# A change to a kernel

A Trainium2 kernel in raw Bass. Each change is traced through the code before it is run; then its result is given, and at the end why.

## The inputs

From the reference program:

~~~python
D_MODEL = 1024
BATCH = 1
SEQ = 256
DEPTH = 2
PLE_DIM = 256
ROPE_THETA = 500000.0
NORM_EPS = 1e-6
Q_BLOCK = 128
DA_HEADS = 4
DA_DQK = 64
DA_DV = 2 * DA_DQK
DA_ROT = DA_DQK // 4
SSD_HEADS = 8
SSD_HEADDIM = 64
SSD_DINNER = SSD_HEADS * SSD_HEADDIM
SSD_GROUPS = 2
SSD_DSTATE = 128
SSD_CONV = 4
SSD_CHUNK = 128
SSD_CONV_DIM = SSD_DINNER + 2 * SSD_GROUPS * SSD_DSTATE
GLA_HEADS = 4
GLA_DK = 64
GLA_DV = 128
GLA_GATE_RANK = 16
GLA_GATE_NORMALIZER = 16.0
GLA_CHUNK = 64
DA_WIDTH = DA_HEADS * DA_DV
GLA_WIDTH = GLA_HEADS * GLA_DV
MIX_WIDTH = DA_WIDTH + SSD_DINNER + GLA_WIDTH
D_FF = -(-8 * D_MODEL // (3 * 256)) * 256
IN_SIZES = (
    DA_HEADS * 2 * DA_DQK,
    DA_HEADS * 2 * DA_DQK,
    DA_WIDTH,
    SSD_DINNER,
    SSD_CONV_DIM,
    SSD_HEADS,
    GLA_HEADS * GLA_DK,
    GLA_HEADS * GLA_DK,
    GLA_WIDTH,
    GLA_WIDTH,
    GLA_GATE_RANK,
)
IN_COLS = sum(IN_SIZES)
IN_SPLITS = tuple(int(v) for v in np.cumsum(IN_SIZES)[:-1])
DEPTH_2 = 1
def setup_inputs(seed=0):
    out = dict(first_inputs(seed))
    for name, value in second_inputs(seed + 1).items():
        if name != "x":
            out[name + "_2"] = value
    return out
def setup_inputs(seed=0):
    import zlib
    import numpy as np
    out = dict(_drawn_inputs(seed))
    spreads = {}
    factors = {'da_q_norm': 3.383,
     'da_k_norm': 4.221,
     'da_lambda_q1': 2.843,
     'da_sub_norm': 3.709,
     'ssd_norm': 2.718,
     'gla_b_gate': 5.251,
     'gla_norm': 3.696,
     'norm1_g_2': 3.499,
     'hg_lower_bounds_2': 3.283,
     'hg_norm_g_2': 5.91,
     'conv_b_2': 3.985,
     'lru_b_r_2': 8.0,
     'lru_b_i_2': 7.051,
     'norm2_g_2': 3.295,
     'b_group_2': 4.441,
     'b_router_2': 5.323,
     'final_g_2': 2.818}
    for name, (base, spread) in spreads.items():
        noise = np.random.default_rng([zlib.crc32(name.encode()), seed]).standard_normal(out[name].shape)
        drawn = base * np.exp(spread * noise) if base else spread * noise
        out[name] = __import__('jax').numpy.asarray(drawn.astype(out[name].dtype))
    for name, factor in factors.items():
        out[name] = (out[name] * factor).astype(out[name].dtype)
    return out
~~~

## The kernel

This version passes the check below. Parts that the changes do not touch are left out, as marked.

~~~python
import math
from contextlib import ExitStack
import concourse.bass as bass
from concourse import mybir
import numpy as np
F32 = mybir.dt.float32
I32 = mybir.dt.int32
ACT = mybir.ActivationFunctionType
ALU = mybir.AluOpType
AX = mybir.AxisListType
P = 128
D = 1024
KD = D // P
SEQ = 256
NT = SEQ // P
DEPTH = 2
# ... lines 17 to 23 left out
GLA_H, GLA_DK, GLA_DV, GLA_C, GLA_RANK = 4, 64, 128, 64, 16
# ... lines 25 to 29 left out
NM = 16
# ... lines 31 to 33 left out
NG, EPG = 4, 8
NE = NG * EPG
# ... lines 36 to 40 left out
LEVELS = [64, 32, 16, 8, 4, 2, 1]
# ... lines 42 to 52 left out
    + [tile for i in range(N_LEVELS) for tile in [(("lev", i), 2)] + [(("unit", u), 1) for u in UNITS_AFTER[i]]]
# ... lines 54 to 60 left out
    for layer in range(DEPTH):
# ... lines 62 to 69 left out
ROWS1 = 58
CP1 = dict(an=0, fn=8, cw=16, cb=48, gb=56)
CP2 = dict(n1=0, lb=8, cw=16, cb=48, br=56, bi=64, lam=72)
BC1 = dict(gq=(0, 64), gk=(64, 64), lq1=(128, 64), lk1=(192, 64), lq2=(256, 64), lk2=(320, 64),
           gsub=(384, 128), dtb=(512, 8), alog=(520, 8), dsk=(528, 8), ssdn=(536, 512), glan=(1048, 128))
# ... lines 75 to 125 left out
def program(nc, d, out):
# ... lines 127 to 139 left out
    with ExitStack() as ctx:
# ... lines 141 to 143 left out
        def sem(name):
            if name not in sems:
                sems[name] = ctx.enter_context(nc.semaphore(name))
            return sems[name]
        ring = sb("weights", [P, NB, SLOT])
        h = sb("h", [P, NT, D])
        hmeta = sb("h_meta", [P, D])
# ... lines 151 to 154 left out
        prow1 = mix[:, 0, 0:P]
        prow2 = mix[:, 0, P:2 * P]
        cp1 = sb("cp1", [P, DEPTH * ROWS1])
        cp2 = sb("cp2", [P, 80])
        gw2 = sb("gw2", [GLA_RANK, DEPTH, 256])
        wrt = sb("wrt", [P, KD, NG + NE])
        ident = sb("ident", [P, P])
        tri = sb("tri", [P, P])
# ... lines 163 to 165 left out
        lev = sb("lev", [P, 8, P])
        xi = sb("xi", [P, P], I32)
        xs_ = sb("xs_", [P, P], I32)
        xf = sb("xf", [P, P])
        pos = sb("pos", [P, NT], I32)
        posf = sb("posf", [P, NT])
        ang = sb("ang", [P, NT, 8])
        angk = sb("angk", [P, NT, 8])
        angi = sb("angi", [P, NT, 8], I32)
        cos = sb("cos", [P, NT, 8])
        passes = sb("passes", [P, 1], I32)
        place_i = sb("place_i", [P, SL], I32)
        sin = sb("sin", [P, NT, 8])
        frq = sb("frq", [P, 8])
        st1 = sb("st1", [P, 64])
        st2 = sb("st2", [P, 64])
        mhalf = sb("mhalf", [P, 64])
# ... lines 183 to 239 left out
        gb = c.take(KD, SEQ)
# ... lines 241 to 249 left out
        S = c.take(2, HG_H, P)
# ... lines 251 to 277 left out
        def bc1v(layer, name):
            o, n = BC1[name]
            return bc[:, layer * NBC1 + o:layer * NBC1 + o + n]
        def bc2v(name):
            o, n = BC2[name]
            return bc[:, o:o + n]
# ... lines 284 to 288 left out
            def next(self, name, by=1):
                self.seen[name] = self.seen.get(name, 0) + by
                return self.seen[name]
# ... lines 292 to 305 left out
        def _(sp):
# ... lines 307 to 356 left out
            sp.wait_ge(sem("xn_ready"), 2 * DEPTH + 3)
# ... lines 358 to 360 left out
        def _(g):
            n = Counts()
            g.memset(ident[:, :], 0.0).then_inc(sem("g_zero"), 1)
# ... lines 364 to 371 left out
            g.affine_select(out=ident[:, :], in_=ident[:, :], compare_op=ALU.not_equal, fill=1.0, base=0,
                            pattern=[[-1, P]], channel_multiplier=1).then_inc(sem("masks"), 1)
            g.affine_select(out=tri[:, :], in_=ones[:, :], compare_op=ALU.is_ge, fill=0.0, base=0,
                            pattern=[[1, P]], channel_multiplier=-1).then_inc(sem("masks"), 1)
            g.affine_select(out=tri64[:, :], in_=tri64[:, :], compare_op=ALU.is_ge, fill=0.0, base=0,
                            pattern=[[1, P]], channel_multiplier=-1).then_inc(sem("masks"), 1)
            g.affine_select(out=neg[:, :], in_=neg[:, :], compare_op=ALU.is_ge, fill=-1e30, base=0,
                            pattern=[[-1, P]], channel_multiplier=1).then_inc(sem("masks"), 1)
            g.iota(xi[:, :], pattern=[[1, P]], base=0, channel_multiplier=0).then_inc(sem("iotas"), 1)
            g.iota(xs_[:, :], pattern=[[0, P]], base=0, channel_multiplier=1).then_inc(sem("iotas"), 1)
            g.iota(place_i[:, :], pattern=[[1, SL]], base=0, channel_multiplier=0).then_inc(sem("iotas"), 1)
# ... lines 383 to 416 stand in the diff
            for layer in range(DEPTH):
                rsqrt(2)
                if layer:
                    g.wait_ge(sem("layer_done"), n.next("layer_done"))
                g.memset(kz[:, :, :], 0.0)
# ... lines 422 to 428 left out
                rsqrt(2)
                g.wait_ge(sem("ptm_free"), n.next("ptm_free"))
                g.dma_start(ptm[:, :, :], d["p"][layer, 0].rearrange("(t p) n -> p t n", p=P)).then_inc(sem("p_loaded"), 16)
            g.wait_ge(sem("layer_done"), n.next("layer_done"))
            for name, key in (("hgn", "hg_norm_g_2"), ("n2", "norm2_g_2"), ("bg", "b_group_2")):
                g.dma_start(bc2v(name), d[key][0].partition_broadcast(P)).then_inc(sem("bc2_loaded"), 16)
            g.dma_start(bc2v("fin"), d["final_g_2"].partition_broadcast(P)).then_inc(sem("bc2_loaded"), 16)
            g.dma_start(bc2v("brt"), d["b_router_2"][0].rearrange("g e -> (g e)").partition_broadcast(P)).then_inc(sem("bc2_loaded"), 16)
            g.memset(lx[:, :, 0:CONV - 1], 0.0).then_inc(sem("zeros"), 1)
            rsqrt(3)
            for i in range(len(LEVELS)):
                g.wait_ge(sem("w_ready"), n.next("w_ready"))
                if i:
                    g.wait_ge(psum_full(TILE["lev", i - 1] + 1), fills(TILE["lev", i - 1] + 1))
# ... lines 443 to 451 left out
        def _(pe):
# ... lines 453 to 476 left out
            def transposes(tile, src, cols, q=P):
                b = claim(tile)
                for j, at in enumerate(cols):
                    ins = nc.tensor.transpose(b[:, q * j:q * j + q], src[0:q, at:at + P], ident[0:q, 0:q])
# ... lines 481 to 503 left out
            pe.wait_ge(sem("rows_loaded"), 16 * 17)
            pe.wait_ge(sem("masks"), 4)
            for i, (src, r) in enumerate(((prow1, DEPTH * ROWS1), (prow2, 80))):
                b = claim(i)
                nc.tensor.transpose(b[:, 0:r], src[0:r, :], ident[0:r, 0:r]).then_inc(psum_full(i), 1)
            ch = 0
            for layer in range(DEPTH):
# ... lines 511 to 513 left out
                for i in range(4):
                    pe.wait_ge(psum_free(T("n1") + i), fills(T("n1") + i))
# ... lines 516 to 596 left out
                    pe.wait_ge(sem("bc_loaded"), 16 * 27)
# ... lines 598 to 733 left out
            for i in range(N_LEVELS):
# ... lines 735 to 740 left out
                for t in range(NT):
                    tile = TILE["lev", i] + t
# ... lines 743 to 768 left out
            for i, name in enumerate(("lr_r", "lr_i")):
# ... lines 770 to 795 left out
            pe.wait_ge(sem("merged_ready"), n.next("merged_ready"))
            ch = rows_out(TILE["wo2"], ch, KD, lambda k, t: mTt[:, k, P * t:P * t + P], True)
            pe.wait_ge(sem("xn_ready"), n.next("xn_ready"))
            norm_turns(TILE["m2"], xn)
            for i in range(4):
                pe.wait_ge(psum_free(TILE["m2"] + i), fills(TILE["m2"] + i))
            pe.wait_ge(sem("bc2_loaded"), 16 * 11)
            b = claim(TILE["rt"])
            for t in range(NT):
                for k in range(KD):
                    ins = mm(b[:, 64 * t:64 * t + NG + NE], xT[:, k, NM + P * t:NM + P * t + P], wrt[:, k, :], start=(k == 0), stop=(k == KD - 1))
            ins.then_inc(psum_full(TILE["rt"]), 1)
            assert ch == N_LOADS, (ch, N_LOADS)
            pe.wait_ge(sem("chosen_ready"), n.next("chosen_ready"))
            b = claim(TILE["rk"])
            mm(b[:, 0:NE], tri[:, :], chosen[:, 0, :], start=True, stop=True)
            mm(b[:, NE:2 * NE], tri[:, :], chosen[:, 1, :], start=True, stop=False)
# ... lines 813 to 823 left out
            def pair(n):
# ... lines 825 to 834 left out
                for t in range(NT):
                    ins = nc.tensor.transpose(psum[2][:, P * t:P * t + P], pickw[:, t, :], ident[:, :])
# ... lines 837 to 878 left out
        def _(act):
            n = Counts()
# ... lines 881 to 891 stand in the diff
                    for t in range(NT):
                        copy(tm[:, t, col:col + 512], T(name) + t, psum[(T(name) + t) % NPS][:, :], func)
                if layer:
                    act.wait_ge(sem("arena_free"), n.next("arena_free"))
                tokens("q", 0)
# ... lines 897 to 902 stand in the diff
                act.wait_ge(sem("conv_sum"), n.next("conv_sum"))
                act.activation(cx[:, :, :], cx[:, :, :], ACT.Silu).then_inc(sem("conv_ready"), 1)
# ... lines 905 to 907 left out
                act.activation(s8[:, 6:8, 0:8], s8[:, 6:8, 0:8], ACT.Exp, scale=-1.0).then_inc(sem("act_step"), 1)
                act.wait_ge(sem("act_step"), n.next("act_step"))
                act.activation(s8[:, 6:8, 0:8], s8[:, 6:8, 0:8], ACT.Ln, bias=1.0).then_inc(sem("softplus_ln"), 1)
                act.activation(s8[:, 8, 0:8], bc1v(layer, "alog"), ACT.Exp).then_inc(sem("softplus_ln"), 1)
# ... lines 912 to 930 left out
                act.activation(gtmp, gtmp, ACT.Exp, scale=-1.0).then_inc(sem("act_step"), 1)
# ... lines 932 to 937 left out
                act.activation(enb, gcum, ACT.Exp, scale=-1.0)
# ... lines 939 to 963 left out
            act.activation(kT, fT, ACT.Sigmoid, scale=-1.0).then_inc(sem("act_step"), 1)
# ... lines 965 to 988 left out
            for i in range(N_LEVELS):
                if i < len(LEVELS):
# ... lines 991 to 993 left out
                    act.activation(wlev, wlev, ACT.Exp, scale=-1.0).then_inc(sem("w_ready"), 1)
# ... lines 995 to 1007 left out
            act.activation(s8[:, 20, 0:8], s8[:, 20, 0:8], ACT.Exp, scale=-1.0).then_inc(sem("act_step"), 1)
# ... lines 1009 to 1011 left out
            act.activation(th, ra, ACT.Tanh, scale=-1.0).then_inc(sem("act_step"), 1)
# ... lines 1013 to 1015 left out
            act.activation(iu[:, :, NM:], iu[:, :, NM:], ACT.Tanh, scale=math.sqrt(2 / math.pi)).then_inc(sem("gelu_tanh"), 1)
# ... lines 1017 to 1037 left out
        def _(v):
            n = Counts()
            TT, TS, STT = nc.vector.tensor_tensor, nc.vector.tensor_scalar, nc.vector.scalar_tensor_tensor
            def bank(tile):
                return psum[tile % NPS]
            def rsqrt(cols, width):
                TS(st1[:, 0:cols], st1[:, 0:cols], 1.0 / width, EPS, ALU.mult, ALU.add).then_inc(sem("power_asked"), 1)
                v.wait_ge(sem("power_done"), n.next("power_done"))
            def norm_rows(layer_gain=None, gain_row=None, meta=False):
                for t in range(NT):
                    nc.vector.tensor_tensor_reduce(out=xn[:, t, :], in0=h[:, t, :], in1=h[:, t, :], scale=1.0, scalar=0.0,
                                                        op0=ALU.mult, op1=ALU.add, accum_out=st1[:, t:t + 1]).then_inc(sem("dve_step"), 1)
                    v.wait_ge(sem("dve_step"), n.next("dve_step"))
                if meta:
                    v.memset(st1[:, 2:3], 1.0).then_inc(sem("dve_step"), 1)
                    v.wait_ge(sem("dve_step"), n.next("dve_step"))
                    nc.vector.tensor_tensor_reduce(out=mflat[0:NM, 0:D], in0=hmeta[0:NM, :], in1=hmeta[0:NM, :], scale=1.0, scalar=0.0,
                                                        op0=ALU.mult, op1=ALU.add, accum_out=st1[0:NM, 2:3]).then_inc(sem("dve_step"), 1)
                    v.wait_ge(sem("dve_step"), n.next("dve_step"))
                rsqrt(3 if meta else 2, D)
                if meta:
                    TS(hmeta[0:NM, :], hmeta[0:NM, :], st2[0:NM, 2:3], None, ALU.mult).then_inc(sem("dve_step"), 1)
                    v.wait_ge(sem("dve_step"), n.next("dve_step"))
                for t in range(NT):
                    ins = TS(xn[:, t, :], h[:, t, :], st2[:, t:t + 1], None, ALU.mult)
                    if gain_row is not None:
                        ins.then_inc(sem("dve_step"), 1)
                        v.wait_ge(sem("dve_step"), n.next("dve_step"))
# ... lines 1066 to 1069 left out
                        ins.then_inc(sem("dve_step"), 1)
                        v.wait_ge(sem("dve_step"), n.next("dve_step"))
            def norm_evac(tile, gain):
                for t in range(NT):
                    for half in range(2):
# ... lines 1075 to 1080 left out
                        else:
                            TT(dst, src, gain[:, 4 * half:4 * half + 4].unsqueeze(2).to_broadcast([P, 4, P]), ALU.mult).then_inc(psum_free(k), 1)
            def add_rows(tile):
                for i in range(4):
                    k = tile + i
                    dst = h[:, i // 2, 512 * (i % 2):512 * (i % 2) + 512]
# ... lines 1087 to 1128 stand in the diff
            for layer in range(DEPTH):
                T = lambda name: TILE[name, layer]
# ... lines 1131 to 1136 stand in the diff
                qk = [tm[:, t, 0:1024].rearrange("p (h d) -> p h d", d=DQK) for t in range(NT)]
                for t in range(NT):
                    TT(xn[:, t, :], tm[:, t, 0:1024], tm[:, t, 0:1024], ALU.mult).then_inc(sem("dve_step"), 1)
                    v.wait_ge(sem("dve_step"), n.next("dve_step"))
                    nc.vector.reduce_sum(st1[:, 16 * t:16 * t + 16], xn[:, t, :].rearrange("p (h d) -> p h d", d=DQK), axis=AX.X).then_inc(sem("dve_step"), 1)
                    v.wait_ge(sem("dve_step"), n.next("dve_step"))
                rsqrt(32, DQK)
                for t in range(NT):
                    TT(qk[t], qk[t], st2[:, 16 * t:16 * t + 16].unsqueeze(2).to_broadcast([P, 16, DQK]), ALU.mult).then_inc(sem("dve_step"), 1)
                    v.wait_ge(sem("dve_step"), n.next("dve_step"))
                    for i, name in enumerate(("gq", "gk")):
                        TT(qk[t][:, 8 * i:8 * i + 8, :], qk[t][:, 8 * i:8 * i + 8, :],
                                bc1v(layer, name).unsqueeze(1).to_broadcast([P, 8, DQK]), ALU.mult).then_inc(sem("dve_step"), 1)
                        v.wait_ge(sem("dve_step"), n.next("dve_step"))
                    x1, x2 = qk[t][:, :, 0:8], qk[t][:, :, 8:16]
                    c_ = cos[:, t, :].unsqueeze(1).to_broadcast([P, 16, 8])
                    s_ = sin[:, t, :].unsqueeze(1).to_broadcast([P, 16, 8])
                    r = [xn[:, t, 128 * i:128 * i + 128].rearrange("p (h d) -> p h d", d=8) for i in range(4)]
                    TT(r[0], x1, c_, ALU.mult).then_inc(sem("dve_step"), 1)
                    v.wait_ge(sem("dve_step"), n.next("dve_step"))
                    TT(r[1], x2, s_, ALU.mult).then_inc(sem("dve_step"), 1)
                    v.wait_ge(sem("dve_step"), n.next("dve_step"))
                    TT(r[2], x2, c_, ALU.mult).then_inc(sem("dve_step"), 1)
                    v.wait_ge(sem("dve_step"), n.next("dve_step"))
                    TT(r[3], x1, s_, ALU.mult).then_inc(sem("dve_step"), 1)
                    v.wait_ge(sem("dve_step"), n.next("dve_step"))
                    TT(x1, r[0], r[1], ALU.subtract).then_inc(sem("dve_step"), 1)
                    v.wait_ge(sem("dve_step"), n.next("dve_step"))
# ... lines 1165 to 1169 left out
                        ins.then_inc(sem("dve_step"), 1)
                        v.wait_ge(sem("dve_step"), n.next("dve_step"))
# ... lines 1172 to 1179 left out
                for m in range(KD):
                    TS(cx[:, m, :], xbc[:, m, 0:SEQ], cpl[:, 16 + m:17 + m], cpl[:, 48 + m:49 + m], ALU.mult, ALU.add).then_inc(sem("dve_step"), 1)
                    v.wait_ge(sem("dve_step"), n.next("dve_step"))
                    for j in range(1, CONV):
                        STT(cx[:, m, :], xbc[:, m, j:j + SEQ], cpl[:, 16 + 8 * j + m:17 + 8 * j + m], cx[:, m, :], ALU.mult, ALU.add).then_inc(sem("dve_step"), 1)
                        v.wait_ge(sem("dve_step"), n.next("dve_step"))
# ... lines 1186 to 1188 left out
                dtb = bc1v(layer, "dtb").unsqueeze(1).to_broadcast([P, NT, 8])
                TT(dtr, dtr, dtb, ALU.add).then_inc(sem("dt_ready"), 1)
                v.wait_ge(sem("dt_ready"), n.next("dt_ready"))
                for i in range(2):
                    nc.vector.tensor_tensor_reduce(out=s8[:, 9:11, :].rearrange("p a b -> p (a b)"), in0=bc1v(layer, f"lq{i + 1}"),
                                                        in1=bc1v(layer, f"lk{i + 1}"), scale=1.0, scalar=0.0, op0=ALU.mult,
                                                        op1=ALU.add, accum_out=s8[:, 5, i:i + 1]).then_inc(sem("dve_step"), 1)
                    v.wait_ge(sem("dve_step"), n.next("dve_step"))
                v.sem_inc(sem("lam_dots"), 1)
                v.wait_ge(sem("lam_exp"), n.next("lam_exp"))
                lam = s8[:, 4, 2:3]
                TT(lam, s8[:, 4, 0:1], s8[:, 4, 1:2], ALU.subtract).then_inc(sem("dve_step"), 1)
                v.wait_ge(sem("dve_step"), n.next("dve_step"))
                TS(lam, lam, lambda_init(layer), None, ALU.add).then_inc(sem("dve_step"), 1)
                v.wait_ge(sem("dve_step"), n.next("dve_step"))
                v.wait_ge(sem("softplus_ln"), n.next("softplus_ln", 2))
                TS(dtr, dtr, 0.0, None, ALU.max).then_inc(sem("dve_step"), 1)
                v.wait_ge(sem("dve_step"), n.next("dve_step"))
                TT(dtr, dtr, s8[:, 6:8, 0:8], ALU.add).then_inc(sem("dve_step"), 1)
                v.wait_ge(sem("dve_step"), n.next("dve_step"))
                dA = s8[:, 2:4, 0:8]
                STT(dA, dtr, -1.0, s8[:, 8, 0:8].unsqueeze(1).to_broadcast([P, NT, 8]), ALU.mult, ALU.mult).then_inc(sem("dve_step"), 1)
                v.wait_ge(sem("dve_step"), n.next("dve_step"))
                v.sem_inc(sem("da_ready"), 1)
                for t in range(NT):
                    o = P * t
                    for i in range(4):
# ... lines 1216 to 1219 left out
                        if t:
                            TS(dst[:, :, 0:P], src[:, :, 0:P], DQK ** -0.5, None, ALU.mult).then_inc(sem("dve_step"), 1)
                            v.wait_ge(sem("dve_step"), n.next("dve_step"))
                        STT(dst[:, :, o:o + P], src[:, :, o:o + P], DQK ** -0.5,
                            neg[:, :].unsqueeze(1).to_broadcast([P, 2, P]), ALU.mult, ALU.add).then_inc(psum_free(k), 1)
                        v.wait_ge(psum_free(k), fills(k))
                    nc.vector.reduce_max(s8[:, 9, 0:8], sc[t], axis=AX.X).then_inc(sem("dve_step"), 1)
                    v.wait_ge(sem("dve_step"), n.next("dve_step"))
                    TT(sc[t], sc[t], s8[:, 9, 0:8].unsqueeze(2).to_broadcast([P, 8, o + P]), ALU.subtract).then_inc(sem("scores_ready"), 1)
# ... lines 1229 to 1237 left out
                for t in range(NT):
# ... lines 1239 to 1241 left out
                    nc.vector.reduce_sum(s8[:, 10, 0:8], s_, axis=AX.X).then_inc(sem("dve_step"), 1)
                    v.wait_ge(sem("dve_step"), n.next("dve_step"))
                    nc.vector.reciprocal(s8[:, 10, 0:8], s8[:, 10, 0:8]).then_inc(sem("dve_step"), 1)
                    v.wait_ge(sem("dve_step"), n.next("dve_step"))
                    TS(s8[:, 10, 4:8], s8[:, 10, 4:8], lam, None, ALU.mult).then_inc(sem("dve_step"), 1)
                    v.wait_ge(sem("dve_step"), n.next("dve_step"))
                    TT(s_, s_, s8[:, 10, 0:8].unsqueeze(2).to_broadcast([P, 8, nk]), ALU.mult).then_inc(sem("dve_step"), 1)
                    v.wait_ge(sem("dve_step"), n.next("dve_step"))
# ... lines 1250 to 1264 left out
                        TT(sq, dd, dd, ALU.mult).then_inc(sem("dve_step"), 1)
                        v.wait_ge(sem("dve_step"), n.next("dve_step"))
                        nc.vector.reduce_sum(st1[:, per * t:per * t + per], sq.rearrange("p (h d) -> p h d", d=width), axis=AX.X).then_inc(sem("dve_step"), 1)
                        v.wait_ge(sem("dve_step"), n.next("dve_step"))
# ... lines 1269 to 1271 left out
                        TT(dd, dd, st2[:, per * t:per * t + per].unsqueeze(2).to_broadcast([P, per, width]), ALU.mult).then_inc(sem("dve_step"), 1)
                        v.wait_ge(sem("dve_step"), n.next("dve_step"))
                        STT(dd, dd, factor, gain, ALU.mult, ALU.mult).then_inc(sem("dve_step"), 1)
                        v.wait_ge(sem("dve_step"), n.next("dve_step"))
                k = T("cumc")
                v.wait_ge(psum_full(k), fills(k))
                nc.vector.tensor_copy(s8[:, 11:13, 0:8], bank(k)[:, 0:32].rearrange("p (t e) -> p t e", t=2)[:, :, 0:8]).then_inc(sem("dve_step"), 1)
                v.wait_ge(sem("dve_step"), n.next("dve_step"))
# ... lines 1280 to 1290 left out
                                ins.then_inc(sem("dve_step"), 1)
                                v.wait_ge(sem("dve_step"), n.next("dve_step"))
# ... lines 1293 to 1302 left out
                    TT(xdt[:, t, :].rearrange("p (h d) -> p h d", d=SSD_P), x3, s8[:, t, 0:8].unsqueeze(2).to_broadcast([P, 8, SSD_P]), ALU.mult).then_inc(sem("dve_step"), 1)
                    v.wait_ge(sem("dve_step"), n.next("dve_step"))
                TT(xdte.rearrange("p a (b d) -> p (a b) d", d=SSD_P), xdt[:, 0, :].rearrange("p (h d) -> p h d", d=SSD_P),
                        s8[:, 13, 8:16].unsqueeze(2).to_broadcast([P, 8, SSD_P]), ALU.mult).then_inc(sem("dve_step"), 1)
                v.wait_ge(sem("dve_step"), n.next("dve_step"))
# ... lines 1308 to 1311 left out
                        TT(dd, dd, cbm[:, 2 * t + gg, :].unsqueeze(1).to_broadcast([P, 4, P]), ALU.mult).then_inc(sem("dve_step"), 1)
# ... lines 1313 to 1325 left out
                TS(gtmp, gtmp, 1.0 / 16.0, None, ALU.mult).then_inc(sem("dve_step"), 1)
# ... lines 1327 to 1334 left out
                TT(gtmp.rearrange("p j (c t) -> p (j c) t", t=GLA_C), c3[:, :, GLA_C - 1:GLA_C].to_broadcast([P, 8, GLA_C]), c3, ALU.subtract).then_inc(sem("dve_step"), 1)
                v.wait_ge(sem("dve_step"), n.next("dve_step"))
                v.sem_inc(sem("gcum_ready"), 1)
                for t in range(NT):
# ... lines 1339 to 1341 left out
                    TT(y3, x3, bc1v(layer, "dsk").unsqueeze(2).to_broadcast([P, 8, SSD_P]), ALU.mult).then_inc(sem("dve_step"), 1)
# ... lines 1343 to 1349 left out
                TT(xdt[:, 1, :].rearrange("p (h d) -> p h d", d=SSD_P), bank(k)[:, :].rearrange("p (h d) -> p h d", d=SSD_P),
                           s8[:, 14, 0:8].unsqueeze(2).to_broadcast([P, 8, SSD_P]), ALU.mult).then_inc(psum_free(k), 1)
# ... lines 1352 to 1363 left out
                STT(qd, gqk[:, 0:2, :], GLA_DK ** -0.5, eb, ALU.mult, ALU.mult).then_inc(sem("dve_step"), 1)
# ... lines 1365 to 1379 left out
                for cc in range(3):
                    k = T("gst") + cc
                    v.wait_ge(psum_full(k), fills(k))
                    for j in range(2):
                        for par in range(2):
                            lo = 64 * par
                            ins = STT(Sh[lo:lo + 64, cc + 1, j, P * par:P * par + P], Sh[lo:lo + 64, cc, j, P * par:P * par + P],
# ... lines 1387 to 1393 left out
                for par in range(2):
                    k = T("gat") + par
                    v.wait_ge(psum_full(k), fills(k))
                    for t in range(NT):
                        ins = TT(attm[:, t, par:4:2, :], bank(k)[:, 256 * t:256 * t + 256].rearrange("p (j l) -> p j l", j=2),
                                 tri64[:, :].unsqueeze(1).to_broadcast([P, 2, P]), ALU.mult)
# ... lines 1400 to 1409 left out
                head_norm(lambda t: mix[:, t, 1024:1536], 8, GLA_DV, bc1v(layer, "glan").unsqueeze(1).to_broadcast([P, 4, GLA_DV]), 1.0)
# ... lines 1411 to 1435 left out
                    TT(h[:, i // 2, o:o + 512], h[:, i // 2, o:o + 512], s_, ALU.add).then_inc(sem("dve_step"), 1)
                    v.wait_ge(sem("dve_step"), n.next("dve_step"))
                v.sem_inc(sem("layer_done"), 1)
                if layer == 0:
                    v.sem_inc(sem("arena_free"), 1)
            v.wait_ge(sem("bc2_loaded"), 16 * 11)
            norm_rows(meta=True)
            norm_evac(TILE["m1"], cp2[:, 0:8])
            k = TILE["mm"]
            v.wait_ge(psum_full(k), fills(k))
            TT(xT[:, 0:8, 0:NM], bank(k)[:, 0:P].rearrange("p (k t) -> p k t", k=8),
                    cp2[:, 0:8].unsqueeze(2).to_broadcast([P, 8, NM]), ALU.mult).then_inc(psum_free(k), 1)
            TT(s8[:, 16, 0:4], cp2[:, 8:12], cp2[:, 12:16], ALU.subtract).then_inc(sem("lbd_ready"), 1)
            v.wait_ge(sem("lbd_ready"), n.next("lbd_ready"))
            v.wait_ge(sem("lb_sig"), n.next("lb_sig"))
            TS(s8[:, 18, 0:4], s8[:, 17, 0:4], -1.0, 1.0, ALU.mult, ALU.add).then_inc(sem("dve_step"), 1)
            v.wait_ge(sem("dve_step"), n.next("dve_step"))
            v.wait_ge(sem("f_sig"), n.next("f_sig"))
            oml = s8[:, 18, 0:4].unsqueeze(2).to_broadcast([P, 4, NTOK])
# ... lines 1455 to 1458 left out
            TT(fT, fT, s8[:, 17, 0:4].unsqueeze(2).to_broadcast([P, 4, NTOK]), ALU.add).then_inc(sem("f_ready"), 1)
# ... lines 1460 to 1468 left out
            TT(fT[:, :, 0:NM], Gm[:, :, NM - 1:NM].to_broadcast([P, 4, NM]), Gm, ALU.subtract).then_inc(sem("dve_step"), 1)
            v.wait_ge(sem("dve_step"), n.next("dve_step"))
            TT(klev[:, :, 0:P], G[:, :, P - 1:P].to_broadcast([P, 4, P]), G[:, :, 0:P], ALU.subtract).then_inc(sem("dve_step"), 1)
# ... lines 1472 to 1488 left out
            def level_diff(i):
                b2 = 2 * LEVELS[i]
                gv = g2.rearrange("p (n b) -> p n b", b=b2)
                TT(w2.rearrange("p (n b) -> p n b", b=b2), gv,
                          gv[:, :, b2 // 2 - 1:b2 // 2].to_broadcast([P, 1024 // b2, b2]), ALU.subtract).then_inc(sem("diff_ready"), 1)
                v.wait_ge(sem("diff_ready"), n.next("diff_ready"))
            level_diff(0)
            for i in range(len(LEVELS) + 1):
                if i < len(LEVELS):
# ... lines 1498 to 1519 left out
            for hh in range(HG_H):
                STT(S[:, 1, hh, :], S[:, 0, hh, :], wlev[:, hh, P - 1:P], S[:, 1, hh, :], ALU.mult, ALU.add).then_inc(sem("dve_step"), 1)
# ... lines 1522 to 1536 left out
            for t in range(NT):
                o3 = oa[:, t, :].rearrange("p (h d) -> p h d", d=P)
                TT(o3, o3, st2[:, 4 * t:4 * t + 4].unsqueeze(2).to_broadcast([P, 4, P]), ALU.mult).then_inc(sem("dve_step"), 1)
                v.wait_ge(sem("dve_step"), n.next("dve_step"))
                TT(oa[:, t, :], oa[:, t, :], bc2v("hgn"), ALU.mult).then_inc(sem("dve_step"), 1)
# ... lines 1542 to 1550 left out
            for m in range(KD):
                TS(xc[:, m, :], lx[:, m, 0:NTOK], cp2[:, 16 + m:17 + m], cp2[:, 48 + m:49 + m], ALU.mult, ALU.add).then_inc(sem("dve_step"), 1)
                v.wait_ge(sem("dve_step"), n.next("dve_step"))
                for j in range(1, CONV):
                    STT(xc[:, m, :], lx[:, m, j:j + NTOK], cp2[:, 16 + 8 * j + m:17 + 8 * j + m], xc[:, m, :], ALU.mult, ALU.add).then_inc(sem("dve_step"), 1)
# ... lines 1556 to 1691 left out
            cnt, np_ = s8[:, 19, 0:1], s8[:, 20, 0:1]
# ... lines 1693 to 1751 left out
~~~

## The check

Each version is built for the chip and then run in the instruction-level simulator with its race detector on. The run must end, and the outputs must be finite and agree with the reference within bounds. A version can fail by a data race, a semaphore race, a deadlock, NaN or inf, wrong values, a read of memory that it has not written, or a refusal by the build. The simulator fills memory that was never written with NaN and refuses most reads of bytes that still belong to an earlier tile. The race detector takes semaphore waits and drains, with what follows from them, as order. Queue order serves between TensorE's matmuls and transposes, except in the row-tile case below; on another engine it does not order a compute instruction's write after an earlier compute instruction's read, whatever the distance. It also counts as data races, when nothing orders them, two engines on one PSUM bank and 32-partition quadrant, reads included; two matmuls from different row tiles of one tiling mode into one bank and quadrant; and two Pool instructions in which different Q7 cores both read or both write the same 16 partitions, the cores being counted from each operand's start partition. A wait on an engine's compute instruction covers its earlier compute instructions. Most reads of SBUF or PSUM bytes last written under another tensor's name are refused, padding included.

## Change 1, to the kernel above

~~~diff
--- before.py
+++ after.py
@@ -383,34 +383,6 @@
             for i in range(8):
                 g.memset(frq[:, i:i + 1], float(np.float32(ROPE_THETA) ** np.float32(-2.0 * i / ROT)))
             g.memset(mhalf[:, :], -0.5).then_inc(sem("consts"), 1)
-            for layer in range(DEPTH):
-                r0 = ROWS1 * layer
-                for name, key, cnt in (("an", "attn_norm", 8), ("fn", "ffn_norm", 8), ("cb", "ssd_conv_b", 8), ("gb", "gla_b_gate", 2)):
-                    g.dma_start(prow1[r0 + CP1[name]:r0 + CP1[name] + cnt, :],
-                                d[key][layer].rearrange("(c p) -> c p", p=P)).then_inc(sem("rows_loaded"), 16)
-                g.dma_start(prow1[r0 + 16:r0 + 48, :],
-                            d["ssd_conv_w"][layer].rearrange("j (c p) -> (j c) p", p=P)).then_inc(sem("rows_loaded"), 16)
-            for name, key, cnt in (("n1", "norm1_g_2", 8), ("cb", "conv_b_2", 8), ("br", "lru_b_r_2", 8),
-                                   ("bi", "lru_b_i_2", 8), ("lam", "lru_lambda_2", 8)):
-                g.dma_start(prow2[CP2[name]:CP2[name] + cnt, :],
-                            d[key][0].rearrange("(c p) -> c p", p=P)).then_inc(sem("rows_loaded"), 16)
-            g.dma_start(prow2[16:48, :], d["conv_w_2"][0].rearrange("j (c p) -> (j c) p", p=P)).then_inc(sem("rows_loaded"), 16)
-            g.dma_start(prow2[8:16, :], d["hg_lower_bounds_2"].rearrange("j (c p) -> (j c) p", p=P)).then_inc(sem("rows_loaded"), 16)
-            g.dma_start(pos[:, :], d["positions"][0].rearrange("(t p) -> p t", p=P),
-                        allow_slow_non_contiguous=True).then_inc(sem("bc_loaded"), 16)
-            for layer in range(DEPTH):
-                for name, key in (("gq", "da_q_norm"), ("gk", "da_k_norm"), ("lq1", "da_lambda_q1"), ("lk1", "da_lambda_k1"),
-                                  ("lq2", "da_lambda_q2"), ("lk2", "da_lambda_k2"), ("gsub", "da_sub_norm"),
-                                  ("dtb", "ssd_dt_bias"), ("alog", "ssd_a_log"), ("dsk", "ssd_d"), ("ssdn", "ssd_norm"),
-                                  ("glan", "gla_norm")):
-                    g.dma_start(bc1v(layer, name), d[key][layer].partition_broadcast(P)).then_inc(sem("bc_loaded"), 16)
-                g.dma_start(gw2[:, layer, :], d["gla_w_gate2"][layer]).then_inc(sem("bc_loaded"), 16)
-            g.dma_start(hmeta[0:NM, :], d["meta_tokens_2"]).then_inc(sem("bc2_loaded"), 16)
-            g.dma_start(wrt[:, :, 0:NG], d["w_group_2"][0].rearrange("(k p) n -> p k n", p=P),
-                        allow_slow_non_contiguous=True).then_inc(sem("bc2_loaded"), 16)
-            for q in range(NG):
-                g.dma_start(wrt[:, :, NG + EPG * q:NG + EPG * q + EPG], d["w_router_2"][0, q].rearrange("(k p) n -> p k n", p=P),
-                            allow_slow_non_contiguous=True).then_inc(sem("bc2_loaded"), 16)
             def rsqrt(cols):
                 g.wait_ge(sem("power_asked"), n.next("power_asked"))
                 g.tensor_tensor(st2[:, 0:cols], st1[:, 0:cols], mhalf[:, 0:cols], ALU.pow).then_inc(sem("power_done"), 1)
@@ -881,11 +853,36 @@
             def copy(dst, tile, src, func=ACT.Copy, **kw):
                 act.wait_ge(psum_full(tile), fills(tile))
                 act.activation(dst, src, func, **kw).then_inc(psum_free(tile), 1)
+            for layer in range(DEPTH):
+                r0 = ROWS1 * layer
+                for name, key, cnt in (("an", "attn_norm", 8), ("fn", "ffn_norm", 8), ("cb", "ssd_conv_b", 8), ("gb", "gla_b_gate", 2)):
+                    act.dma_start(prow1[r0 + CP1[name]:r0 + CP1[name] + cnt, :],
+                                d[key][layer].rearrange("(c p) -> c p", p=P)).then_inc(sem("rows_loaded"), 16)
+                act.dma_start(prow1[r0 + 16:r0 + 48, :],
+                            d["ssd_conv_w"][layer].rearrange("j (c p) -> (j c) p", p=P)).then_inc(sem("rows_loaded"), 16)
+            for name, key, cnt in (("n1", "norm1_g_2", 8), ("cb", "conv_b_2", 8), ("br", "lru_b_r_2", 8),
+                                   ("bi", "lru_b_i_2", 8), ("lam", "lru_lambda_2", 8)):
+                act.dma_start(prow2[CP2[name]:CP2[name] + cnt, :],
+                            d[key][0].rearrange("(c p) -> c p", p=P)).then_inc(sem("rows_loaded"), 16)
+            act.dma_start(prow2[16:48, :], d["conv_w_2"][0].rearrange("j (c p) -> (j c) p", p=P)).then_inc(sem("rows_loaded"), 16)
+            act.dma_start(prow2[8:16, :], d["hg_lower_bounds_2"].rearrange("j (c p) -> (j c) p", p=P)).then_inc(sem("rows_loaded"), 16)
+            act.dma_start(pos[:, :], d["positions"][0].rearrange("(t p) -> p t", p=P),
+                        allow_slow_non_contiguous=True).then_inc(sem("bc_loaded"), 16)
+            for layer in range(DEPTH):
+                for name, key in (("gq", "da_q_norm"), ("gk", "da_k_norm"), ("lq1", "da_lambda_q1"), ("lk1", "da_lambda_k1"),
+                                  ("lq2", "da_lambda_q2"), ("lk2", "da_lambda_k2"), ("gsub", "da_sub_norm"),
+                                  ("dtb", "ssd_dt_bias"), ("alog", "ssd_a_log"), ("dsk", "ssd_d"), ("ssdn", "ssd_norm"),
+                                  ("glan", "gla_norm")):
+                    act.dma_start(bc1v(layer, name), d[key][layer].partition_broadcast(P)).then_inc(sem("bc_loaded"), 16)
+                act.dma_start(gw2[:, layer, :], d["gla_w_gate2"][layer]).then_inc(sem("bc_loaded"), 16)
+            act.dma_start(hmeta[0:NM, :], d["meta_tokens_2"]).then_inc(sem("bc2_loaded"), 16)
+            act.dma_start(wrt[:, :, 0:NG], d["w_group_2"][0].rearrange("(k p) n -> p k n", p=P),
+                        allow_slow_non_contiguous=True).then_inc(sem("bc2_loaded"), 16)
+            for q in range(NG):
+                act.dma_start(wrt[:, :, NG + EPG * q:NG + EPG * q + EPG], d["w_router_2"][0, q].rearrange("(k p) n -> p k n", p=P),
+                            allow_slow_non_contiguous=True).then_inc(sem("bc2_loaded"), 16)
             for i, (dst, r) in enumerate(((cp1, DEPTH * ROWS1), (cp2, 80))):
                 copy(dst[:, :], i, psum[i][:, 0:r])
-            act.wait_ge(sem("angle_ready"), n.next("angle_ready"))
-            act.activation(sin[:, :, :], ang[:, :, :], ACT.Sin).then_inc(sem("sin_done"), 1)
-            act.activation(cos[:, :, :], ang[:, :, :], ACT.Sin, scale=0.5).then_inc(sem("sin_done"), 1)
             for layer in range(DEPTH):
                 T = lambda name: TILE[name, layer]
                 def tokens(name, col, func=ACT.Copy):
@@ -897,6 +894,10 @@
                 tokens("k", 512)
                 copy(lrT[0:GLA_RANK, :], T("lr"), psum[T("lr") % NPS][0:GLA_RANK, 0:SEQ])
                 copy(s8[:, 0:2, 0:8], T("dt"), psum[T("dt") % NPS][:, 0:16].rearrange("p (t e) -> p t e", t=2))
+                if layer == 0:
+                    act.wait_ge(sem("angle_ready"), n.next("angle_ready"))
+                    act.activation(sin[:, :, :], ang[:, :, :], ACT.Sin).then_inc(sem("sin_done"), 1)
+                    act.activation(cos[:, :, :], ang[:, :, :], ACT.Sin, scale=0.5).then_inc(sem("sin_done"), 1)
                 for i in range(4):
                     b = psum[(T("xbc") + i) % NPS]
                     copy(xbc[:, 2 * i:2 * i + 2, CONV - 1:], T("xbc") + i, b[:, :].rearrange("p (m t) -> p m t", m=2))
@@ -1087,42 +1088,6 @@
                     v.wait_ge(psum_full(k), fills(k))
                     TT(dst, dst, bank(k)[:, :], ALU.add).then_inc(psum_free(k), 1)
                     v.wait_ge(psum_free(k), fills(k))
-            v.wait_ge(sem("iotas"), n.next("iotas", 3))
-            TT(xi[:, :], xi[:, :], xs_[:, :], ALU.bitwise_xor).then_inc(sem("dve_step"), 1)
-            v.wait_ge(sem("dve_step"), n.next("dve_step"))
-            nc.vector.tensor_copy(xf[:, :], xi[:, :]).then_inc(sem("dve_step"), 1)
-            v.wait_ge(sem("dve_step"), n.next("dve_step"))
-            v.wait_ge(sem("masks"), 4)
-            TT(xf[:, :], xf[:, :], tri[:, :], ALU.mult).then_inc(sem("dve_step"), 1)
-            v.wait_ge(sem("dve_step"), n.next("dve_step"))
-            for i, b in enumerate(LEVELS):
-                TS(lev[:, i, :], xf[:, :], float(b), None, ALU.is_ge).then_inc(sem("dve_step"), 1)
-                v.wait_ge(sem("dve_step"), n.next("dve_step"))
-                STT(lev[:, i, :], xf[:, :], float(2 * b), lev[:, i, :], ALU.is_lt, ALU.mult).then_inc(sem("dve_step"), 1)
-                v.wait_ge(sem("dve_step"), n.next("dve_step"))
-            nc.vector.tensor_copy(lev[:, 7, :], ident[:, :]).then_inc(sem("dve_step"), 1)
-            v.wait_ge(sem("dve_step"), n.next("dve_step"))
-            v.wait_ge(sem("bc_loaded"), 16 * 27)
-            v.wait_ge(sem("consts"), 1)
-            nc.vector.tensor_copy(posf[:, :], pos[:, :]).then_inc(sem("dve_step"), 1)
-            v.wait_ge(sem("dve_step"), n.next("dve_step"))
-            TT(ang[:, :, :], posf[:, :].unsqueeze(2).to_broadcast([P, NT, 8]), frq[:, :].unsqueeze(1).to_broadcast([P, NT, 8]), ALU.mult).then_inc(sem("dve_step"), 1)
-            v.wait_ge(sem("dve_step"), n.next("dve_step"))
-            TS(angk[:, :, :], ang[:, :, :], 1.0 / (2 * math.pi), None, ALU.mult).then_inc(sem("dve_step"), 1)
-            v.wait_ge(sem("dve_step"), n.next("dve_step"))
-            TS(angk[:, :, :], angk[:, :, :], 12582912.0, None, ALU.add).then_inc(sem("dve_step"), 1)
-            v.wait_ge(sem("dve_step"), n.next("dve_step"))
-            TS(angk[:, :, :], angk[:, :, :], 12582912.0, None, ALU.subtract).then_inc(sem("dve_step"), 1)
-            v.wait_ge(sem("dve_step"), n.next("dve_step"))
-            for part in (6.28125, 0.0019350051879882812, 3.0199158e-07):
-                STT(ang[:, :, :], angk[:, :, :], -part, ang[:, :, :], ALU.mult, ALU.add).then_inc(sem("dve_step"), 1)
-                v.wait_ge(sem("dve_step"), n.next("dve_step"))
-            TS(ang[:, :, :], ang[:, :, :], 3.1415925, -3.1415925, ALU.min, ALU.max).then_inc(sem("angle_ready"), 1)
-            v.wait_ge(sem("sin_done"), n.next("sin_done", 2))
-            TT(cos[:, :, :], cos[:, :, :], cos[:, :, :], ALU.mult).then_inc(sem("dve_step"), 1)
-            v.wait_ge(sem("dve_step"), n.next("dve_step"))
-            TS(cos[:, :, :], cos[:, :, :], -2.0, 1.0, ALU.mult, ALU.add).then_inc(sem("dve_step"), 1)
-            v.wait_ge(sem("dve_step"), n.next("dve_step"))
             v.wait_ge(sem("x_loaded"), 16)
             v.wait_ge(psum_free(0), fills(0))
             v.wait_ge(psum_free(1), fills(1))
@@ -1131,6 +1096,43 @@
                 cpl = cp1[:, ROWS1 * layer:ROWS1 * layer + ROWS1]
                 norm_rows()
                 norm_evac(T("n1"), cpl[:, 0:8])
+                if layer == 0:
+                    v.wait_ge(sem("iotas"), n.next("iotas", 3))
+                    TT(xi[:, :], xi[:, :], xs_[:, :], ALU.bitwise_xor).then_inc(sem("dve_step"), 1)
+                    v.wait_ge(sem("dve_step"), n.next("dve_step"))
+                    nc.vector.tensor_copy(xf[:, :], xi[:, :]).then_inc(sem("dve_step"), 1)
+                    v.wait_ge(sem("dve_step"), n.next("dve_step"))
+                    v.wait_ge(sem("masks"), 4)
+                    TT(xf[:, :], xf[:, :], tri[:, :], ALU.mult).then_inc(sem("dve_step"), 1)
+                    v.wait_ge(sem("dve_step"), n.next("dve_step"))
+                    for i, b in enumerate(LEVELS):
+                        TS(lev[:, i, :], xf[:, :], float(b), None, ALU.is_ge).then_inc(sem("dve_step"), 1)
+                        v.wait_ge(sem("dve_step"), n.next("dve_step"))
+                        STT(lev[:, i, :], xf[:, :], float(2 * b), lev[:, i, :], ALU.is_lt, ALU.mult).then_inc(sem("dve_step"), 1)
+                        v.wait_ge(sem("dve_step"), n.next("dve_step"))
+                    nc.vector.tensor_copy(lev[:, 7, :], ident[:, :]).then_inc(sem("dve_step"), 1)
+                    v.wait_ge(sem("dve_step"), n.next("dve_step"))
+                    v.wait_ge(sem("bc_loaded"), 16 * 27)
+                    v.wait_ge(sem("consts"), 1)
+                    nc.vector.tensor_copy(posf[:, :], pos[:, :]).then_inc(sem("dve_step"), 1)
+                    v.wait_ge(sem("dve_step"), n.next("dve_step"))
+                    TT(ang[:, :, :], posf[:, :].unsqueeze(2).to_broadcast([P, NT, 8]), frq[:, :].unsqueeze(1).to_broadcast([P, NT, 8]), ALU.mult).then_inc(sem("dve_step"), 1)
+                    v.wait_ge(sem("dve_step"), n.next("dve_step"))
+                    TS(angk[:, :, :], ang[:, :, :], 1.0 / (2 * math.pi), None, ALU.mult).then_inc(sem("dve_step"), 1)
+                    v.wait_ge(sem("dve_step"), n.next("dve_step"))
+                    TS(angk[:, :, :], angk[:, :, :], 12582912.0, None, ALU.add).then_inc(sem("dve_step"), 1)
+                    v.wait_ge(sem("dve_step"), n.next("dve_step"))
+                    TS(angk[:, :, :], angk[:, :, :], 12582912.0, None, ALU.subtract).then_inc(sem("dve_step"), 1)
+                    v.wait_ge(sem("dve_step"), n.next("dve_step"))
+                    for part in (6.28125, 0.0019350051879882812, 3.0199158e-07):
+                        STT(ang[:, :, :], angk[:, :, :], -part, ang[:, :, :], ALU.mult, ALU.add).then_inc(sem("dve_step"), 1)
+                        v.wait_ge(sem("dve_step"), n.next("dve_step"))
+                    TS(ang[:, :, :], ang[:, :, :], 3.1415925, -3.1415925, ALU.min, ALU.max).then_inc(sem("angle_ready"), 1)
+                    v.wait_ge(sem("sin_done"), n.next("sin_done", 2))
+                    TT(cos[:, :, :], cos[:, :, :], cos[:, :, :], ALU.mult).then_inc(sem("dve_step"), 1)
+                    v.wait_ge(sem("dve_step"), n.next("dve_step"))
+                    TS(cos[:, :, :], cos[:, :, :], -2.0, 1.0, ALU.mult, ALU.add).then_inc(sem("dve_step"), 1)
+                    v.wait_ge(sem("dve_step"), n.next("dve_step"))
                 for i in range(2):
                     v.wait_ge(psum_free(T("q") + i), fills(T("q") + i))
                     v.wait_ge(psum_free(T("k") + i), fills(T("k") + i))
~~~

### Trace

1. The hunks in order.
 - Pool hunk: 17 row DMAs (`prow1`, `prow2`; `rows_loaded`), `pos`, 24 `bc1v` loads and 2 `gw2` loads (`bc_loaded`), and `hmeta` and `wrt` (6 on `bc2_loaded`) leave the Pool queue.
 - First Activation hunk: the same DMAs are issued as `act.dma_start` ahead of the two copies into `cp1` and `cp2`; the two Sin activations leave.
 - Second Activation hunk: the Sin pair (`ang`, `sin`, `cos`; `angle_ready`, `sin_done`) returns under `if layer == 0`, after the `dt` copy.
 - First Vector hunk: the mask and angle block (`xi`, `xf`, `lev`, `posf`, `ang`, `angk`, `cos`; waits on `iotas`, `masks`, `bc_loaded`, `consts`, `sin_done`) leaves the place before `x_loaded`.
 - Second Vector hunk: that block returns under `if layer == 0`, after `norm_evac(T("n1"), ...)`.

2. DMA counts. `rows_loaded`: each layer has 4 + 1 = 5, two layers 10; then 5 + 1 + 1 = 7; total 17, which meets `pe.wait_ge(sem("rows_loaded"), 16 * 17)`. `bc_loaded`: 1 + 2 × (12 + 1) = 27, matching `16 * 27`. `bc2_loaded`: 1 + 1 + 4 = 6 from Activation, and 3 + 1 + 1 = 5 still from Pool, total 11, matching `16 * 11`. Could two issuing queues let a wait on `bc2_loaded` be met early? Both printed waits ask for the full 176, so every increment is needed whichever lands first. This closes.

3. Legality of the moved DMAs. They are plain copies or row broadcasts from DRAM to SBUF, with no transpose and no accumulate. The Trainium skill's DMA page ties accumulation and casts to the Pool queue; no accumulation appears, and the buffers with a printed dtype (`pos` as I32) give no sign of a cast. A broadcast source may repeat. Descriptor counts are small: `wrt` has 128 × 8 × 36 elements in total, over several DMAs, spread over 16 engines.

4. Does any moved DMA write bytes that someone has earlier touched? `prow1` and `prow2` lie in `mix`, and their reads are the two PE transposes after `rows_loaded`. Later users of `mix` on Vector come after `psum_free(0)` and `psum_free(1)`, which follow those transposes. `bc2v` overlays `bc`; Pool writes it after the last `layer_done`, which Vector increments after its `bc_loaded` wait. `cp1` and `cp2` are written by the copies after `psum_full`. This closes.

5. Deadlock through the moved Sin pair. In layer 0 Vector runs `norm_rows()`, `norm_evac`, then computes `ang` and increments `angle_ready`, then waits `sin_done` for 2. Activation first drains `q`, `k`, `lr` and `dt`. Do those need anything that Vector does after the block? Their matmuls need the normalised activations that `norm_evac` wrote, before the block. Vector's next step after the block is itself the wait for `psum_free(T("q") + i)`, so the printed order has no cycle. PE's wait for `bc_loaded` depends on DMAs issued before any Activation wait. Line-level claims between 516 and 596 are left out; nothing printed forms a cycle.

6. Vector's own readers. In layer 0 `gq`, `gk` and `sin` are first used after the returned block, and `cos` inside it behind the `sin_done` wait, so `bc_loaded` and `sin_done` precede them. `neg` and `tri64` are used after the `masks` wait. Activation's read of `bc1v(layer, "alog")` comes after its `angle_ready` wait, and Vector increments that after `bc_loaded`. `norm_evac` reads `cp1` behind the `psum_free` waits. The block runs only once, so `n.next("iotas", 3)` is 3 and `sin_done` 2. These close.

7. Which waits went along with the moved block, and who else relied on them? The block holds `v.wait_ge(sem("consts"), 1)`. `consts` is incremented by `g.memset(mhalf[:, :], -0.5).then_inc(sem("consts"), 1)`. `mhalf` is read by Pool's own `g.tensor_tensor(st2[:, 0:cols], st1[:, 0:cols], mhalf[:, 0:cols], ALU.pow)`. The only wait that Pool makes before that read is `g.wait_ge(sem("power_asked"), ...)`.
 Before the change the chain was: memset of `mhalf`, `consts` = 1, Vector's wait, Vector's `norm_rows()`, its `power_asked` increment, Pool's wait, Pool's read. The order was carried by Vector.

8. After the change, the first trip. Vector waits `x_loaded`, `psum_free(0)` and `psum_free(1)`, then runs two `tensor_tensor_reduce` into `st1[:, 0:1]` and `st1[:, 1:2]`, then `rsqrt(2, D)`, which makes `power_asked` 1. Its wait for `consts` now stands after `norm_rows()` and `norm_evac`. Pool wakes at `power_asked` = 1 and reads `mhalf[:, 0:2]`.

9. Does another chain cover the memset of `mhalf`? `psum_free(0)` follows Activation's copy, which follows PE's transpose, which follows `pe.wait_ge(sem("masks"), 4)`. The fourth `masks` increment is on the `neg` affine_select. A wait covers that instruction and the earlier ones, but the three iotas, the eight `frq` memsets and the `mhalf` memset come later in Pool's order. `rows_loaded` used to be incremented by DMAs that Pool issued after the memset; those are now issued by Activation, which has not waited on Pool. `x_loaded` counts a load, not a Pool instruction. The `iotas` wait too stands after `norm_rows()`, and would not reach as far as `mhalf`. Lines 383 to 416 of Pool's program stand complete in the diff, and there is no wait on `consts` in them.

10. Could Pool's queue order serve instead? The check takes semaphore waits and drains as order and gives queue order only to TensorE. The memset of `mhalf` and the `tensor_tensor` are now adjacent Pool instructions, with only a wait between them for a count that does not depend on the memset. The Trainium skill's GPSIMD page says that an instruction's completion gates what waits on its semaphore and does not hold back the next Pool instruction. Each core does handle its own partitions in sequence, so a chip would probably return −0.5; the detector asks for a chain of waits, and none exists for these bytes. The write by the memset and the read by the pow are unordered in every schedule.

11. The remaining places. `frq` is read by Vector after the `consts` wait, which covers the eight earlier memsets. `ident` and `tri` are read by Vector after `masks`. `place_i` and the iotas keep their wait inside the block. Pool's next calls of `rsqrt` in layer 0 come after Vector's `consts` wait, so only the first read of `mhalf` is exposed. `kz` is cleared by Pool after the first `rsqrt(2)`, which itself follows Vector's `psum_free` waits, as before.

12. Weighing. Counts, DMA legality and the Sin ordering hold. The fault is the lost order between Pool's memset of `mhalf` and its first pow read, since Vector's `consts` wait moved behind the `power_asked` increment and the covering DMAs left Pool. It is independent of timing and is met at the first norm. The forecast is a data race on `mhalf`; the remaining doubt is whether the detector accepts a read after a write within Pool's queue.

Verdict before the run: it fails with a data race (chance of passing: 14 in 100).

### Result

The version failed with a data race.

~~~text
RaceCondition: Single-core race (core 0)
READ(mhalf) without proper synchronization with prior op WRITE(mhalf) which is Pool instruction #27, but this READ is only synchronized with Pool instructions through #15.
Prior Instruction I-370 :  PL Memset out=[dt.float32@mhalf_set:[[64, 128], [1, 64]]] mode=Const constant=3204448256  update:S[consts]++1
Current Instruction I-372 :  PL TensorTensor wait:S[power_asked]>=1 out=[dt.float32@st2_set:[[64, 128], [1, 2]]] in=[dt.float32@st1_set:[[64, 128], [1, 2]], dt.float32@mhalf_set:[[64, 128], [1, 2]]] op=AluOpType.pow  update:S[power_done]++1
~~~

## Trying a fix

Step 9 of the trace found this: Pool instruction #15 is the `neg` affine_select, the fourth `masks` increment; three iotas and eight `frq` memsets lead to #27, the `mhalf` memset (I-370). I-372 reads it. Pool's own `consts` wait supplies the order for every later pow.

~~~diff
--- before.py
+++ after.py
@@ -384,4 +384,5 @@
                 g.memset(frq[:, i:i + 1], float(np.float32(ROPE_THETA) ** np.float32(-2.0 * i / ROT)))
             g.memset(mhalf[:, :], -0.5).then_inc(sem("consts"), 1)
+            g.wait_ge(sem("consts"), 1)
             def rsqrt(cols):
                 g.wait_ge(sem("power_asked"), n.next("power_asked"))
~~~

The new wait stands between the memset and every pow, so I-372 is ordered after instruction #27 and all before it. `consts` is raised once, by that memset, which waits for nothing later, so no cycle and no count changes; Vector's wait still holds. The remaining risk is a second race that the first one hid, likely in left-out lines that relied on the early `bc_loaded` or `iotas` wait. Chance of passing: 88 in 100.

The patched version stopped with an error in the simulator.

~~~text
RuntimeError: Attempt to update semaphore #138 bc2_loaded in software dma but it must start at 0 and instead its value is 96
~~~

### A second try, on top of the first

The first cause held: the `mhalf` race is no longer reported, and a second fault that it hid now shows. The message says that a software DMA updates `bc2_loaded`, which must start at 0 and stands at 96. The change moved `hmeta` and five `wrt` loads, 1 + 1 + 4 = 6, to `act.dma_start`, and 6 × 16 = 96. Pool still issues five loads into `bc2v` (three in the loop, `fin`, `brt`) on the same semaphore, after the last `layer_done`. So one semaphore serves both kinds of queue, hardware first. A repair has to give each kind its own semaphore and make the readers wait for 16 * 6 and 16 * 5. That keeps the moved loads on Activation. `rows_loaded` and `bc_loaded` moved whole, and the printed `p_loaded` increment is Pool's alone.

~~~diff
--- before.py
+++ after.py
@@ -773,5 +773,6 @@
             for i in range(4):
                 pe.wait_ge(psum_free(TILE["m2"] + i), fills(TILE["m2"] + i))
-            pe.wait_ge(sem("bc2_loaded"), 16 * 11)
+            pe.wait_ge(sem("wrt_loaded"), 16 * 6)
+            pe.wait_ge(sem("bc2_loaded"), 16 * 5)
             b = claim(TILE["rt"])
             for t in range(NT):
@@ -877,10 +878,10 @@
                     act.dma_start(bc1v(layer, name), d[key][layer].partition_broadcast(P)).then_inc(sem("bc_loaded"), 16)
                 act.dma_start(gw2[:, layer, :], d["gla_w_gate2"][layer]).then_inc(sem("bc_loaded"), 16)
-            act.dma_start(hmeta[0:NM, :], d["meta_tokens_2"]).then_inc(sem("bc2_loaded"), 16)
+            act.dma_start(hmeta[0:NM, :], d["meta_tokens_2"]).then_inc(sem("wrt_loaded"), 16)
             act.dma_start(wrt[:, :, 0:NG], d["w_group_2"][0].rearrange("(k p) n -> p k n", p=P),
-                        allow_slow_non_contiguous=True).then_inc(sem("bc2_loaded"), 16)
+                        allow_slow_non_contiguous=True).then_inc(sem("wrt_loaded"), 16)
             for q in range(NG):
                 act.dma_start(wrt[:, :, NG + EPG * q:NG + EPG * q + EPG], d["w_router_2"][0, q].rearrange("(k p) n -> p k n", p=P),
-                            allow_slow_non_contiguous=True).then_inc(sem("bc2_loaded"), 16)
+                            allow_slow_non_contiguous=True).then_inc(sem("wrt_loaded"), 16)
             for i, (dst, r) in enumerate(((cp1, DEPTH * ROWS1), (cp2, 80))):
                 copy(dst[:, :], i, psum[i][:, 0:r])
@@ -1442,5 +1443,6 @@
                 if layer == 0:
                     v.sem_inc(sem("arena_free"), 1)
-            v.wait_ge(sem("bc2_loaded"), 16 * 11)
+            v.wait_ge(sem("wrt_loaded"), 16 * 6)
+            v.wait_ge(sem("bc2_loaded"), 16 * 5)
             norm_rows(meta=True)
             norm_evac(TILE["m1"], cp2[:, 0:8])
~~~

Pool's first load into `bc2v` now finds `bc2_loaded` at 0, and its five loads bring it to 80, which both readers ask for. The six Activation loads bring the new semaphore to 96, also asked for in full before `hmeta` and `wrt` are read. The cost is one semaphore more. A left-out wait for 176 on `bc2_loaded` would deadlock, and a later hidden fault remains possible; both look unlikely. Chance of passing: 86 in 100.

The patched version passed the check.

The run bears out both repairs together: the `consts` wait, and `bc2_loaded` kept for Pool's loads. The semaphore split was not run without that wait, and nothing was run on a chip. Together they cure both reported faults, keep the change whole and cost one semaphore. The second try's "A repair has to give each kind its own semaphore" is too strict: leaving the six moved loads on Pool would also let the first software DMA find `bc2_loaded` at 0, but it would take back that part of the change. PE's wait for `16 * 5` is kept though its printed matmuls read only `wrt`. The first forecast placed a hidden fault in left-out lines; it stood in printed ones.

## Why change 1 failed

The rule for the first fault is the check's: on Pool, queue order does not order this read after the write. Before the change, Vector's `consts` wait ahead of `norm_rows()` let `power_asked` carry the memset's completion back to Pool.

The second rule is a limit on the semaphore: at the first software DMA that updates it, it must stand at 0. The Trainium skill's DMA page also asks for a dedicated semaphore that is 0 at its first DMA use. Before the change all 11 loads on `bc2_loaded` came from Pool, so its first software DMA found 0.

Harm on a chip from the `mhalf` order is unclear and was not run. Both operands give each core the same partitions, whereas the stale read measured on the GPSIMD page concerns different cores.

The trace in hindsight. Steps 7 to 9 decided the first fault and hold on the printed lines. Step 7's "The only wait that Pool makes before that read" rests partly on left-out lines after the `g_zero` memset; the first message shows that no wait reached the `mhalf` memset. Step 12's "covering DMAs" is unproven: issue of a DMA on Pool is not shown to prove the memset finished, and Vector's `consts` wait is the certain former protection. Step 10's "probably return −0.5" is a guess, not run.

The first result settles step 12's doubt about a read after a write in Pool's queue. The second run shows what step 2 missed: its sum of 11 is right, but "This closes" does not hold, because it asked only whether the wait could be met early and not whether the two kinds of queue may share `bc2_loaded`. Step 3 judged the moved DMAs one by one and did not look at their semaphore either, so step 12's "Counts, DMA legality and the Sin ordering hold" claims too much about the DMAs. The pass of the patched version shows no deadlock in the left-out matmul lines of step 5.

To carry over. When a wait is moved later on one engine, list every other engine whose order ran through it, including the engine that made the increment, and recheck that engine's own later reads, such as Pool's pow read of `mhalf` here. When DMAs move to another engine, check also which DMAs stay behind on their semaphore: those issued from Pool need one that still stands at 0 at their first.
